# A change to a kernel

A Trainium2 kernel in raw Bass. Each change is traced through the code before it is run; then its result is given, and at the end why.

## The inputs

From the reference program:

~~~python
D_MODEL = 1024
BATCH = 1
SEQ = 512
DEPTH = 1
DEC_BATCH = 1
DEC_SEQ = 64
PAST_LEN = 512
CHUNK = 64
HEAD_DIM = 64
SWA_HEADS = 8
SWA_KV_HEADS = 2
SWA_GROUP = SWA_HEADS // SWA_KV_HEADS
WINDOW = 128
WINDOW_CHUNKS = WINDOW // CHUNK
SB_HEADS = 8
SB_BLOCK = 128
N_BUCKETS = 32
MAX_DISTANCE = 128
D_FF = 4 * D_MODEL
EPS = 1e-6
NEG_INF = -1e30
SWA_Q = SWA_HEADS * HEAD_DIM
SWA_KV = SWA_KV_HEADS * HEAD_DIM
SB_W = SB_HEADS * HEAD_DIM
D_IN = SWA_Q + 2 * SWA_KV + 3 * SB_W + 2 * D_MODEL
SPLITS = (SWA_Q, SWA_Q + SWA_KV, SWA_Q + 2 * SWA_KV, SWA_Q + 2 * SWA_KV + SB_W,
          SWA_Q + 2 * SWA_KV + 2 * SB_W, SWA_Q + 2 * SWA_KV + 3 * SB_W)
kernel_name = "streaming_swa_sink_stickbreak_hybrid_step"
_drawn_inputs = setup_inputs
def setup_inputs(seed: int = 0) -> dict:
    key = jax.random.key(seed)
    ks = jax.random.split(key, 20)
    f = jnp.float32
    def nrm(k, shape, scale):
        return jax.random.normal(k, shape, f) * scale
    swa_cache = min(WINDOW, PAST_LEN)
    return {
        "x_prompt": nrm(ks[0], (BATCH, SEQ, D_MODEL), 1.0),
        "x_sample": nrm(ks[1], (DEC_BATCH, DEC_SEQ, D_MODEL), 1.0),
        "cache_swa_k": nrm(ks[2], (DEPTH, DEC_BATCH, swa_cache, SWA_KV_HEADS, HEAD_DIM), 1.0),
        "cache_swa_v": nrm(ks[3], (DEPTH, DEC_BATCH, swa_cache, SWA_KV_HEADS, HEAD_DIM), 1.0),
        "cache_sb_k": nrm(ks[4], (DEPTH, DEC_BATCH, PAST_LEN, SB_HEADS, HEAD_DIM), 1.0),
        "cache_sb_v": nrm(ks[5], (DEPTH, DEC_BATCH, PAST_LEN, SB_HEADS, HEAD_DIM), 1.0),
        "rel_bias_table": nrm(ks[6], (N_BUCKETS, SWA_HEADS), 0.1),
        "g_norm1": 1.0 + nrm(ks[7], (DEPTH, D_MODEL), 0.05),
        "w_in": nrm(ks[8], (DEPTH, D_MODEL, D_IN), D_MODEL ** -0.5),
        "swa_sinks": nrm(ks[9], (DEPTH, SWA_HEADS), 0.5),
        "w_proj_a": nrm(ks[10], (DEPTH, SWA_Q, D_MODEL), SWA_Q ** -0.5),
        "w_proj_b": nrm(ks[11], (DEPTH, SB_W, D_MODEL), SB_W ** -0.5),
        "w_out": nrm(ks[12], (DEPTH, D_MODEL, D_MODEL), D_MODEL ** -0.5),
        "g_norm2": 1.0 + nrm(ks[13], (DEPTH, D_MODEL), 0.05),
        "w_up": nrm(ks[14], (DEPTH, D_MODEL, D_FF), D_MODEL ** -0.5),
        "w_down": nrm(ks[15], (DEPTH, D_FF, D_MODEL), D_FF ** -0.5),
        "g_final": 1.0 + nrm(ks[16], (D_MODEL,), 0.05),
    }
def setup_inputs(seed=0):
    import zlib
    import numpy as np
    out = dict(_drawn_inputs(seed))
    spreads = {}
    factors = {'cache_sb_k': 2.857, 'rel_bias_table': 8.0, 'swa_sinks': 8.0}
    for name, (base, spread) in spreads.items():
        noise = np.random.default_rng([zlib.crc32(name.encode()), seed]).standard_normal(out[name].shape)
        drawn = base * np.exp(spread * noise) if base else spread * noise
        out[name] = __import__('jax').numpy.asarray(drawn.astype(out[name].dtype))
    for name, factor in factors.items():
        out[name] = (out[name] * factor).astype(out[name].dtype)
    return out
~~~

## The kernel

This version passes the check below. Parts that the changes do not touch are left out, as marked.

~~~python
from contextlib import ExitStack
import numpy as np
import concourse.bass as bass
from concourse import mybir
F32 = mybir.dt.float32
F32R = mybir.dt.float32r
BF16 = mybir.dt.bfloat16
I32 = mybir.dt.int32
ALU = mybir.AluOpType
ACT = mybir.ActivationFunctionType
P = 128
D = 1024
KT = D // P
SEQ, NEW = 512, 64
TOK = SEQ + NEW
HALF = TOK // 2
TT = SEQ // P
PAST, WIN, CH = 512, 128, 64
HD, SBH, SWH, KVH = 64, 8, 8, 2
# ... lines 20 to 22 left out
NEG = -1e30
SIGN = -2 ** 31
QKV = 18
QA, KA, VA, QB, KB, VB = 0, 4, 5, 6, 10, 14
GATES = QKV * P
NB, RELS = 32, 384
# ... lines 29 to 31 left out
def width(t):
    return P if t < TT else NEW
def build(nc, x_prompt, x_sample, cache_swa_k, cache_swa_v, cache_sb_k, cache_sb_v, rel_table, g1, w_in, sinks,
          w_pa, w_pb, w_out, g2, w_up, w_down, gf, consts, onehot, y_prompt, y_sample, p_swa_k, p_swa_v,
          p_sb_k, p_sb_v, s_swa_k, s_swa_v, s_sb_k, s_sb_v):
    with ExitStack() as ctx:
        def sem(name):
            return ctx.enter_context(nc.semaphore(name))
        base = -(-nc.sbuf_base // 64) * 64
        def at(name, shape, dt, off):
            return nc.alloc_sbuf_tensor_at(name, shape, dt, offset=base + off)
# ... lines 43 to 48 left out
        w_hi = keep("w_hi", [P, 4, KT, P], F32R)
        w_lo = keep("w_lo", [P, 4, KT, P], F32R)
        raw = keep("raw", [P, 2, KT, 2 * P])
        a_hi = keep("a_hi", [P, KT, TOK], F32R)
        a_lo = keep("a_lo", [P, KT, TOK], F32R)
        xoff = top[0]
        xT = keep("xT", [P, KT, TOK])
        rms = keep("rms", [P, TOK])
        ident = keep("ident", [P, P])
# ... lines 58 to 64 left out
        nsink = keep("nsink", [P, SWH])
# ... lines 66 to 74 left out
        def work(name, shape, off, dt=F32):
            return at(name, shape, dt, wk + off)
        qkvT = work("qkvT", [P, QKV, TOK], 0)
        sp_hi = work("sp_hi", [P, SBW], 32256, F32R)
        sp_lo = work("sp_lo", [P, SBW], 37888, F32R)
        oa_hi = work("oa_hi", [P, 4, TOK], 43520, F32R)
        oa_lo = work("oa_lo", [P, 4, TOK], 43520 + 9216, F32R)
        gate = work("gate", [P, KT, TOK], 43520)
        m_a = work("m_a", [P, KT, TOK], 61952)
        ob_hi = work("ob_hi", [P, 4, TOK], 80384, F32R)
        ob_lo = work("ob_lo", [P, 4, TOK], 80384 + 9216, F32R)
        sp = work("sp", [P, SBW], 8192)
        cV = work("cV", [P, 4, 512], 0)
        k_st = work("k_st", [P, SEQ], 0)
        q_st = work("q_st", [P, SEQ], 2048)
# ... lines 90 to 97 stand in the diff
        s_sw = work("s_sw", [P, 2, 2, 2 * P], 70144)
# ... lines 99 to 105 stand in the diff
        oneh = work("oneh", [NB, RELS], 97024)
        table = work("table", [NB, SWH], 99072)
        x_rows = work("x_rows", [P, TT + 1, D], 61952)
        junk = work("junk", [P, D], 82432)
        rrep = work("rrep", [P, TT + 1, P], 86528)
        cst = work("cst", [P, 448], 89088)
        grow = work("grow", [2 * KT, P], 99200)
# ... lines 113 to 120 left out
        gf_b = work("gf_b", [P, D], 73472)
        rrep2 = work("rrep2", [P, TT + 1, P], 77568)
        pan = ctx.enter_context(nc.psum_tensor("pan", [P, 2, 2, 512], F32))
        att = ctx.enter_context(nc.psum_tensor("att", [P, 4, 512], F32))
        x_spill = nc.dram_tensor("x_spill", [P, KT, TOK], F32, kind="Internal").ap()
        toep = nc.dram_tensor("toep", [SWH, P, RELS], F32, kind="Internal").ap()
        raw_in = [sem("raw_in0"), sem("raw_in1")]
        w_hi_ready, w_lo_ready = sem("w_hi_ready"), sem("w_lo_ready")
        tile_out = sem("tile_out")
        tile_taken = sem("tile_taken")
        x_in = [sem(f"x_in{t}") for t in range(TT + 1)]
        const_in = sem("const_in")
        consts_ready = sem("consts_ready")
        gcol_out, gcol_ready = sem("gcol_out"), sem("gcol_ready")
        xT_out, xT_ready, h_hi_ready, h_ready = sem("xT_out"), sem("xT_ready"), sem("h_hi_ready"), sem("h_ready")
# ... lines 136 to 142 stand in the diff
        negm_ready, snk_ready, exp_ready, den_ready, rden_ready = sem("negm_ready"), sem("snk_ready"), sem("exp_ready"), sem("den_ready"), sem("rden_ready")
        p_ready, pT_out, pT_ready, swo_out, swo_hi, swo_taken = sem("p_ready"), sem("pT_out"), sem("pT_ready"), sem("swo_out"), sem("swo_hi"), sem("swo_taken")
        rows_out, vrows_ready, krows_ready = sem("rows_out"), sem("vrows_ready"), sem("krows_ready")
# ... lines 146 to 152 stand in the diff
        sq_ready, sq_added, h2_hi_ready, h2_ready = sem("sq_ready"), sem("sq_added"), sem("h2_hi_ready"), sem("h2_ready")
        uf_ready, u_hi_ready, u_ready = sem("uf_ready"), sem("u_hi_ready"), sem("u_ready")
        xo_out, xo_ready, gf_in, y_ready_v, y_ready_a = sem("xo_out"), sem("xo_ready"), sem("gf_in"), sem("y_ready_v"), sem("y_ready_a")
        zero_ready = sem("zero_ready")
        stored = sem("stored")
        def sw_cols(t):
            return slice(0, WIN + NEW) if t == TT else slice(P, 2 * P) if t == 0 else slice(0, 2 * P)
# ... lines 160 to 167 left out
        def first_panel(b):
            return b * 4 + 2
        def slot4(j):
            return (j + 2) % 4
# ... lines 172 to 174 left out
        PROMPT_KB = {0: (0, 0, 0, 512), 1: (2, 1024, 128, 384), 2: (1, 512, 256, 256), 3: (1, 768, 256, 256)}
        SAMPLE_KB = {0: (0, 0), 1: (0, 256), 2: (1, 512), 3: (1, 768), 4: (2, 1024)}
        PROMPT_ORDER, SAMPLE_ORDER = "BCA", "CBA"
        SW_ORDER = [TT, 0, 1, 2, 3]
        block = ctx.enter_context(nc.Block())
        @block.sync
        def _(sp_):
# ... lines 182 to 228 left out
            for rows, prompt, sample in ((kR, p_sb_k, s_sb_k), (vR, p_sb_v, s_sb_v)):
                sp_.dma_start(prompt.rearrange("(t p) n -> p t n", p=P), rows[:, 0:TT, :]).then_inc(stored, 16)
                sp_.dma_start(sample, rows[0:NEW, TT, :]).then_inc(stored, 16)
# ... lines 232 to 236 left out
            load(1, 21, wide(w_out, 0), 40)
            load(0, 22, wide(w_out, 1), 42)
            sp_.wait_ge(sbo_taken, 10)
# ... lines 240 to 245 stand in the diff
                                           [:, 4 * h:4 * h + 4, bass.ts(c * 4 + d, 256)]), c * 16 + 48 + 2 * d)
                for d in range(4):
# ... lines 248 to 255 stand in the diff
            sp_.wait_ge(y_ready_v, 3)
            sp_.dma_start(y_sample, x_out[0:NEW, TT, :]).then_inc(stored, 16)
# ... lines 258 to 269 stand in the diff
                                        w_hi[:, slot, :, :].bitcast(F32), ALU.subtract).then_inc(w_lo_ready, 1)
            split(0, 0, 0, 1)
            split(1, 0, 1, 2)
            with pool.Fori(0, 7) as b:
                for j in range(4):
                    split(slot4(j), 1 - j // 2, j % 2, first_panel(b) + j + 1)
# ... lines 276 to 281 left out
            with pool.Fori(9, BODIES) as b:
                for j in range(4):
                    split(slot4(j), 1 - j // 2, j % 2, first_panel(b) + j + 1)
        @block.scalar
        def _(act):
            def round_w(panel, j, loads):
                act.wait_ge(raw_in[1 - j // 2], loads * 32)
# ... lines 289 to 296 stand in the diff
                act.wait_ge(x_in[t], 16)
# ... lines 298 to 305 stand in the diff
            act.wait_ge(gcol_ready, 1)
            for k in range(KT):
                act.wait_ge(xT_ready, k + 1)
                nc.scalar.activation(a_hi[:, k, :], xT[:, k, :], ACT.Copy, scale=gcol[:, k:k + 1]).then_inc(h_hi_ready, 1)
            act.wait_ge(mean_ready, 1)
            nc.scalar.activation(rtok[:, 0:TT + 1], ss[:, 0:TT + 1], ACT.Sqrt).then_inc(root_ready, 1)
            act.preload_act_table_set("natural_log_exp_and_others")
# ... lines 313 to 322 stand in the diff
                        return i * 10 + (5 * q + n)
                    def exps(n):
                        w, r = width(SW_ORDER[n]), (5 * q + n) % 2
                        ks = sw_cols(SW_ORDER[n])
# ... lines 327 to 331 left out
                    def take_pT(n):
                        t, r = SW_ORDER[n], (5 * q + n) % 2
                        act.wait_ge(pT_out, g(n) + 1)
                        if t == TT:
                            for kb, kn in ((0, P), (1, NEW)):
                                last = nc.scalar.activation(pT[0:kn, r, 2 * kb:2 * kb + 2, 0:NEW],
                                                            att[0:kn, 2, kb * 256:kb * 256 + 256].rearrange("p (e n) -> p e n", e=2)[:, :, 0:NEW], ACT.Copy)
                        else:
# ... lines 340 to 378 stand in the diff
                    act.wait_ge(nabs_ready, u * 3 + n + 1)
                    nc.scalar.activation(sp[:, cs], sp[:, cs], ACT.Exp).then_inc(e_ready, 1)
                    if n:
                        ln(u, n - 1, order, wid)
                ln(u, 2, order, wid)
            def ln(u, n, order, wid):
                cs = slice(BANK[order[n]], BANK[order[n]] + wid[order[n]])
                act.wait_ge(e_ready, u * 3 + n + 1)
                nc.scalar.activation(sp[:, cs], sp[:, cs], ACT.Ln, bias=1.0).then_inc(l_ready, 1)
# ... lines 388 to 421 left out
            for n in range(KT):
                act.wait_ge(mf_ready, n + 1)
                nc.scalar.activation(a_hi[:, proj_tile(n), :], mg[:, n % 2, 1, :], ACT.Copy).then_inc(m_hi_ready, 1)
                if n % 2:
                    round_next(9, n // 2)
            for n in range(KT):
                act.wait_ge(tile_taken, 2 * (first_panel(10) + n) + 2)
                nc.scalar.activation(h_hi[:, n, :], xT[:, n, :], ACT.Copy, scale=gcol[:, KT + n:KT + n + 1]).then_inc(h2_hi_ready, 1)
                act.wait_ge(sq_added, n + 1)
                nc.scalar.activation(sq[:, n % 2, :], xT[:, n, :], ACT.Square).then_inc(sq_ready, 1)
                round_next(10 + n // 4, n % 4)
            def root(n):
                act.wait_ge(mean_ready, n)
# ... lines 435 to 445 stand in the diff
                with act.Fori(0, 2) as i:
                    for j in range(4):
# ... lines 448 to 453 stand in the diff
                act.wait_ge(tile_taken, 2 * (first_panel(26) + n) + 2)
                if n >= 2:
                    act.wait_ge(sq_added, 10 + n)
# ... lines 457 to 459 left out
            for t in (1, 3):
                nc.scalar.activation(x_out[:, t, :], x_out[:, t, :], ACT.Copy, scale=rtok[:, t:t + 1]).then_inc(y_ready_a, 1)
        @block.vector
        def _(dve):
            dve.wait_ge(const_in, 6 * 16)
# ... lines 465 to 491 left out
            def token_rms(n, spread=True):
# ... lines 493 to 495 left out
                if spread:
                    out = (rrep, rrep2)[n - 1]
                    nc.vector.tensor_copy(out[:], rtok[:, 0:TT + 1].unsqueeze(2).to_broadcast([P, TT + 1, P])).then_inc(rrep_ready, 1)
# ... lines 499 to 502 left out
            nc.vector.tensor_scalar(ss[:, 0:TT + 1], ss[:, 0:TT + 1], 1.0 / D, EPS, ALU.mult, ALU.add).then_inc(mean_ready, 1)
            token_rms(1)
            def take_qkv(panel, tile, buf):
                dve.wait_ge(tile_out, 2 * panel + 2)
                nc.vector.scalar_tensor_tensor(out=halves(qkvT[:, tile, :]), in0=pan_out(buf), scalar=qscale_of(tile),
# ... lines 508 to 539 stand in the diff
                    def scores(n):
                        t, r = SW_ORDER[n], (5 * q + n) % 2
                        w, ks = width(t), sw_cols(t)
                        dve.wait_ge(sc_out, g(n) + 1)
# ... lines 544 to 550 stand in the diff
                        ns = nsink[0:w, bass.ds(i * 4 + 2 * q, 2)]
                        nc.vector.scalar_tensor_tensor(out=negm[0:w, r, :], in0=mx[0:w, r, :], scalar=-1.0, in1=ns,
                                                       op0=ALU.mult, op1=ALU.min).then_inc(negm_ready, 1)
                        dve.wait_ge(negm_ready, g(n) + 1)
                        nc.vector.tensor_tensor(snk[0:w, r, :], negm[0:w, r, :], ns, ALU.subtract).then_inc(snk_ready, 1)
                    def norm(n):
                        t, r = SW_ORDER[n], (5 * q + n) % 2
                        w, ks = width(t), sw_cols(t)
                        dve.wait_ge(exp_ready, g(n) + 1)
                        nc.vector.tensor_tensor(den[0:w, r, :], den[0:w, r, :], snk[0:w, r, :], ALU.add).then_inc(den_ready, 1)
                        dve.wait_ge(den_ready, g(n) + 1)
                        nc.vector.reciprocal(rden[0:w, r, :], den[0:w, r, :]).then_inc(rden_ready, 1)
                        dve.wait_ge(rden_ready, g(n) + 1)
# ... lines 564 to 571 stand in the diff
                            last = nc.vector.tensor_tensor(oa_lo[e * HD:(e + 1) * HD, i * 2 + q, c0:c0 + w],
# ... lines 573 to 603 stand in the diff
                    cs = slice(BANK[bank], BANK[bank] + w)
                    dve.wait_ge(z_out, u * 3 + (n + 1))
                    nc.vector.tensor_scalar(sp[:, cs].bitcast(I32), att[:, BANK[bank] // 512, 0:w].bitcast(I32), SIGN, None,
                                            ALU.bitwise_or).then_inc(nabs_ready, 1)
                for n, bank in enumerate(order):
                    w = wid[bank]
                    cs = slice(BANK[bank], BANK[bank] + w)
                    dve.wait_ge(l_ready, u * 3 + (n + 1))
                    nc.vector.scalar_tensor_tensor(out=sp[:, cs], in0=att[:, BANK[bank] // 512, 0:w], scalar=0.0, in1=sp[:, cs],
                                                   op0=ALU.max, op1=ALU.add).then_inc(sp_ready, 1)
# ... lines 614 to 618 left out
            for u in range(2):
                sb_sums(u, SAMPLE_ORDER, SAMPLE_W)
                for n in range(4 * u, 4 * u + 4):
                    dve.wait_ge(tile_out, 2 * first_panel(4) + n + 1)
                    nc.vector.tensor_copy(halves(m_a[:, proj_tile(n), :]), pan_out(n % 2)).then_inc(tile_taken, 1)
# ... lines 624 to 639 stand in the diff
                        dve.wait_ge(sbo_hi, u + 1)
                        nc.vector.tensor_tensor(ob_lo[q * HD:(q + 1) * HD, i, 0:SEQ], att[0:HD, 3, :],
                                                ob_hi[q * HD:(q + 1) * HD, i, 0:SEQ].bitcast(F32), ALU.subtract).then_inc(sbo_taken, 1)
            def m_low(n):
                dve.wait_ge(m_hi_ready, n + 1)
                nc.vector.tensor_tensor(a_lo[:, proj_tile(n), :], mg[:, n % 2, 1, :], a_hi[:, proj_tile(n), :].bitcast(F32),
                                        ALU.subtract).then_inc(m_ready, 1)
            dve.wait_ge(ma_gated, KT)
            dve.wait_ge(gate_ready, 2 * KT)
            for n in range(KT):
                dve.wait_ge(tile_out, 2 * first_panel(9) + n + 1)
# ... lines 651 to 717 left out
        def _(pe):
            def mm3(out, wh, wl, xh, xl, first, last):
                for n, (w, x) in enumerate(((wh, xh), (wh, xl), (wl, xh))):
                    for h in range(2):
                        got = nc.tensor.matmul(out[:, h, 0:HALF], w, x[:, h * HALF:(h + 1) * HALF],
                                               start=first and n == 0, stop=last and n == 2)
                return got
            def panel(number, slot, buf, hi, lo, ks=range(KT), part=(0, KT), ready=None, taken=True):
                if part[0] == 0:
                    pe.wait_ge(w_lo_ready, number + 1)
                    if taken:
                        pe.wait_ge(tile_taken, 2 * number - 2)
                for n in range(*part):
                    k = ks[n]
                    if ready:
                        pe.wait_ge(ready[0], ready[1] + n + 1)
# ... lines 734 to 744 stand in the diff
            nc.tensor.matmul(att[0:SWH, 3, 0:RELS], table[:], oneh[:], start=True, stop=True).then_inc(frow_out, 1)
            pe.wait_ge(consts_ready, 1)
            nc.tensor.transpose(att[:, 2, 0:2 * KT], grow[:], ident[0:2 * KT, 0:2 * KT]).then_inc(gcol_out, 1)
            for k in range(KT):
                for t in range(TT + 1):
                    n = width(t)
                    if k == 0:
                        pe.wait_ge(x_in[t], 16)
                    if t == 0 and k == 1:
                        pe.wait_ge(frow_ready, 1)
# ... lines 755 to 757 left out
                    got = nc.tensor.transpose(att_wide(k % 2)[:, t * P:t * P + n], x_rows[0:n, t, k * P:(k + 1) * P], ident[0:n, 0:n])
                got.then_inc(xT_out, 1)
            panel(0, 0, 0, a_hi, a_lo, ready=(h_ready, 0), taken=False)
            def spread_rms(n, rep):
                pe.wait_ge(rrep_ready, n)
                for t in range(TT + 1):
                    w = width(t)
                    got = nc.tensor.matmul(att_wide(0)[:, t * P:t * P + w], rep[0:w, t, :], ident[0:w, 0:w], start=True, stop=True)
                got.then_inc(rms_out, 1)
            pe.wait_ge(xT_ready, KT)
# ... lines 768 to 775 stand in the diff
            for t in range(TT):
                nc.tensor.transpose(att[:, 0, t * P:(t + 1) * P], qkvT[:, VA, t * P:(t + 1) * P], ident[:])
            nc.tensor.transpose(att[0:NEW, 1, 0:P], qkvT[:, VA, SEQ:TOK], ident[:])
# ... lines 779 to 786 stand in the diff
                    def scores(n):
# ... lines 788 to 798 stand in the diff
                    def transpose_p(n):
                        t, r = SW_ORDER[n], (5 * q + n) % 2
                        w = width(t)
# ... lines 802 to 804 left out
                        for kb, _, kn in key_blocks(t):
                            for e in range(2):
                                c = (2 * kb + e) * P
                                got = nc.tensor.transpose(att[0:kn, 2, c:c + w], s_sw[0:w, r, e, kb * P:kb * P + kn], ident[0:w, 0:w])
                        got.then_inc(pT_out, 1)
                    def values(n):
                        t, r = SW_ORDER[n], (5 * q + n) % 2
                        w, blocks = width(t), key_blocks(t)
                        pe.wait_ge(pT_ready, g(n) + 1)
                        if g(n):
# ... lines 815 to 824 stand in the diff
                    transpose_p(0)
                    scores(2)
# ... lines 827 to 830 left out
                    part(1, (0, 4))
# ... lines 832 to 834 left out
                    transpose_p(3)
                    part(1, (4, KT))
# ... lines 837 to 862 stand in the diff
                rows = slice(u * HD, (u + 1) * HD)
                acc(att[:, 2, 0:4 * NEW], ident_b[:], smask[:], start=True)
                for h in range(4):
                    got = acc(att[0:NEW, 2, h * NEW:(h + 1) * NEW], qkvT[rows, KB + h, SEQ:TOK], qkvT[rows, QB + h, SEQ:TOK], stop=h == 3)
                got.then_inc(z_out, 1)
                for kbs in ((2, 3), (0, 1)):
                    for kb in kbs:
                        bank, c = SAMPLE_KB[kb]
                        for h in range(4):
                            got = acc(att[:, bank, c % 512 + h * NEW:c % 512 + (h + 1) * NEW], cKT[rows, h, kb * P:(kb + 1) * P],
                                      qkvT[rows, QB + h, SEQ:TOK], start=kb % 2 == 0 and h == 0, stop=kb % 2 == 1 and h == 3)
                    got.then_inc(z_out, 1)
            def tails(u, order, banks):
                for n, bank in enumerate(order):
                    pe.wait_ge(sp_split, u * 3 + (n + 1))
                    for out, terms in banks[bank]:
                        for m, (matrix, lo, c, w) in enumerate(terms):
                            for part in (sp_hi, sp_lo):
                                got = acc(out[:, lo:lo + w], matrix[:], part[:, c:c + w], stop=m == len(terms) - 1 and part is sp_lo)
                    got.then_inc(tail_out, 1)
            sample_tails = {bank: [] for bank in "ABC"}
            for kb in (4, 3, 2, 1, 0):
                bank, c = SAMPLE_KB[kb]
# ... lines 886 to 888 left out
            for kb in (3, 2, 1, 0):
                bank, c, q0, w = PROMPT_KB[kb]
                prompt_tails["ABC"[bank]].append((att[:, bank, c % 512:c % 512 + w],
                                                  [(suffix if k2 == kb else neg_ones, PROMPT_KB[k2][2] - q0, PROMPT_KB[k2][1], PROMPT_KB[k2][3])
                                                   for k2 in range(kb, 4)]))
            for u in range(2):
# ... lines 895 to 900 stand in the diff
                half_panel(18 + 2 * u, 0, slot4(2 * u), oa_hi, oa_lo)
                half_panel(18 + 2 * u, 1, slot4(2 * u), oa_hi, oa_lo)
                half_panel(19 + 2 * u, 0, slot4(2 * u + 1), oa_hi, oa_lo)
                tails(u, SAMPLE_ORDER, sample_tails)
                half_panel(19 + 2 * u, 1, slot4(2 * u + 1), oa_hi, oa_lo)
                pe.wait_ge(a_ready, 3 * u + 3)
                if u:
                    pe.wait_ge(sbo_taken, u)
                for h in range(4):
                    c = (2 * h + u) * HD
                    for kb in range(5):
                        v = vR[:, TT, c:c + HD] if kb == 4 else cV[:, kb, c:c + HD]
                        k0 = SAMPLE_KB[kb][1] + h * NEW
                        got = nc.tensor.matmul(att[0:HD, 3, h * NEW:(h + 1) * NEW], v, sp[:, k0:k0 + NEW], start=kb == 0, stop=kb == 4)
# ... lines 915 to 929 left out
            with pe.Fori(0, 4) as i:
                pe.wait_ge(sb_staged, i + 1)
                for q in range(2):
# ... lines 933 to 935 left out
                    number = first_panel(i + 5) + 2 * q
                    panel(number, slot4(2 * q), 0, a_hi, a_lo)
                    panel(number + 1, slot4(2 * q + 1), 1, a_hi, a_lo, part=(0, 4))
                    tails(u, PROMPT_ORDER, prompt_tails)
# ... lines 940 to 953 stand in the diff
                panel(first_panel(11) + j, slot4(j), j % 2, a_hi, a_lo)
            def feature_sums(n):
                for t in range(TT + 1):
                    w = width(t)
                    got = nc.tensor.matmul(att[0:w, 0, t:t + 1], sq_sum[:, t * P:t * P + w], ones1[:], start=True, stop=True)
                got.then_inc(ss_out, 1)
# ... lines 960 to 1026 left out
~~~

## The check

Each version is built for the chip and then run in the instruction-level simulator with its race detector on. The run must end, and the outputs must be finite and agree with the reference within bounds. A version can fail by a data race, a semaphore race, a deadlock, NaN or inf, wrong values, a read of memory that it has not written, or a refusal by the build. The simulator fills memory that was never written with NaN and refuses most reads of bytes that still belong to an earlier tile. The race detector takes semaphore waits and drains, with what follows from them, as order. Queue order serves between TensorE's matmuls and transposes, except in the row-tile case below; on another engine it does not order a compute instruction's write after an earlier compute instruction's read, whatever the distance. It also counts as data races, when nothing orders them, two engines on one PSUM bank and 32-partition quadrant, reads included; two matmuls from different row tiles of one tiling mode into one bank and quadrant; and two Pool instructions in which different Q7 cores both read or both write the same 16 partitions, the cores being counted from each operand's start partition. A wait on an engine's compute instruction covers its earlier compute instructions. Most reads of SBUF or PSUM bytes last written under another tensor's name are refused, padding included.

## Change 1, to the kernel above

~~~diff
--- before.py
+++ after.py
@@ -90,8 +90,7 @@
         v_st = work("v_st", [P, TT, P], 4096)
         vR = at("vR", [P, TT + 1, 512], F32, xoff)
         cKT = at("cKT", [P, 4, PAST], F32, xoff + 10240)
-        qa_st = at("qa_st", [HD, 4, TOK], F32, xoff + 4096)
-        b_st = at("b_st", [P, 4, 2 * P], F32, xoff)
+        qa_odd = at("qa_odd", [HD, 4, TOK], F32, xoff)
         kR = work("kR", [P, TT + 1, 512], 80384)
         ckR = work("ckR", [P, 4, 512], 90624)
         bias = work("bias", [P, SWH, 2 * P], 61952)
@@ -99,7 +98,6 @@
         pT = work("pT", [P, 2, 4, P], 74240)
         ka_st = work("ka_st", [HD, KVH, KEYS], 80384)
         vaR = work("vaR", [P, 6, P], 86016)
-        va_st = work("va_st", [P, 6, HD], 91904)
         kaR = work("kaR", [P, 2, P], 93440)
         ckaR = work("ckaR", [P, P], 94464)
         frow = work("frow", [SWH, RELS], 94976)
@@ -136,7 +134,7 @@
         ss_ready, ss_out, mean_ready, root_ready, rtok_ready = sem("ss_ready"), sem("ss_out"), sem("mean_ready"), sem("root_ready"), sem("rtok_ready")
         rrep_ready, rms_out, rms_ready = sem("rrep_ready"), sem("rms_out"), sem("rms_ready")
         spilled = sem("spilled")
-        frow_out, frow_ready, toep_out, bias_in, bias_ready = sem("frow_out"), sem("frow_ready"), sem("toep_out"), sem("bias_in"), sem("bias_ready")
+        frow_out, frow_ready, toep_out, bias_in = sem("frow_out"), sem("frow_ready"), sem("toep_out"), sem("bias_in")
         ca_in = sem("ca_in")
         va_out, va_rows = sem("va_out"), sem("va_rows")
         sw_staged, sc_out, max_ready = sem("sw_staged"), sem("sc_out"), sem("max_ready")
@@ -146,7 +144,7 @@
         csb_in, ckT_out, ckT_ready = sem("csb_in"), sem("ckT_out"), sem("ckT_ready")
         z_out, nabs_ready, e_ready, l_ready = sem("z_out"), sem("nabs_ready"), sem("e_ready"), sem("l_ready")
         sp_ready, sp_hi_ready, sp_split, tail_out, a_ready = sem("sp_ready"), sem("sp_hi_ready"), sem("sp_split"), sem("tail_out"), sem("a_ready")
-        sbo_out, sbo_hi, sbo_taken, sb_staged = sem("sbo_out"), sem("sbo_hi"), sem("sbo_taken"), sem("sb_staged")
+        sbo_out, sbo_hi, sbo_taken, sb_staged, v_staged = sem("sbo_out"), sem("sbo_hi"), sem("sbo_taken"), sem("sb_staged"), sem("v_staged")
         gate_ready, ma_gated = sem("gate_ready"), sem("ma_gated")
         mf_ready, m_hi_ready, m_ready = sem("mf_ready"), sem("m_hi_ready"), sem("m_ready")
         x_back = sem("x_back")
@@ -240,6 +238,8 @@
             sp_.dma_start(xT[:], x_spill).then_inc(x_back, 16)
             load(1, 23, wide(w_out, 2), 44)
             load(0, 24, wide(w_out, 3), 46)
+            sp_.wait_ge(m_ready, KT)
+            sp_.dma_start(gf_b[:], gf.unsqueeze(0).to_broadcast([P, D])).then_inc(gf_in, 16)
             with sp_.Fori(0, 4) as c:
                 for d in range(4):
                     load(1 - d % 2, None, (lambda h, c=c, d=d: w_up.rearrange("(k p) n -> p k n", p=P)
@@ -248,8 +248,6 @@
                     load(1 - d % 2, None, (lambda h, c=c, d=d: w_down.rearrange("(c k p) n -> c p k n", p=P, k=KT)
                                            [bass.ds(c, 1), :, 4 * h:4 * h + 4, d * 256:(d + 1) * 256]
                                            .rearrange("c p k n -> (c p) k n")), c * 16 + 56 + 2 * d)
-            sp_.wait_ge(m_ready, KT)
-            sp_.dma_start(gf_b[:], gf.unsqueeze(0).to_broadcast([P, D])).then_inc(gf_in, 16)
             for t in range(TT):
                 sp_.wait_ge((y_ready_v, y_ready_a)[t % 2], t // 2 + 1)
                 sp_.dma_start(y_prompt[t * P:(t + 1) * P, :], x_out[:, t, :]).then_inc(stored, 16)
@@ -258,12 +256,6 @@
             sp_.wait_ge(stored, (6 + 4 + TT + 1) * 16)
         @block.gpsimd
         def _(pool):
-            pool.dma_start(cst[:], consts).then_inc(const_in, 16)
-            pool.dma_start(grow[0:KT, :], g1.rearrange("(k p) -> k p", p=P)).then_inc(const_in, 16)
-            pool.dma_start(grow[KT:2 * KT, :], g2.rearrange("(k p) -> k p", p=P)).then_inc(const_in, 16)
-            pool.dma_start(oneh[:], onehot).then_inc(const_in, 16)
-            pool.dma_start(table[:], rel_table).then_inc(const_in, 16)
-            pool.dma_start(nsink[:], sinks.unsqueeze(0).to_broadcast([P, SWH])).then_inc(const_in, 16)
             def split(slot, rs, j, ready):
                 pool.wait_ge(w_hi_ready, ready)
                 nc.gpsimd.tensor_tensor(w_lo[:, slot, :, :], raw[:, rs, :, j * P:(j + 1) * P],
@@ -289,8 +281,20 @@
                 act.wait_ge(tile_out, 2 * panel - 6)
                 nc.scalar.activation(w_hi[:, slot4(j), :, :], raw[:, 1 - j // 2, :, (j % 2) * P:(j % 2 + 1) * P],
                                      ACT.Copy).then_inc(w_hi_ready, 1)
+            def round_at(n):
+                act.wait_ge(raw_in[n // 2 % 2], (n // 4 + 1) * 32)
+                act.wait_ge(tile_out, 2 * n - 6)
+                nc.scalar.activation(w_hi[:, n % 4, :, :], raw[:, n // 2 % 2, :, (n % 2) * P:(n % 2 + 1) * P], ACT.Copy).then_inc(w_hi_ready, 1)
             def round_next(b, j):
                 round_w(first_panel(b) + 4 + j, j, b + 2 + (j // 2))
+            act.dma_start(table[:], rel_table).then_inc(const_in, 16)
+            act.dma_start(oneh[:], onehot).then_inc(const_in, 16)
+            act.dma_start(cst[:], consts).then_inc(const_in, 16)
+            act.dma_start(grow[0:KT, :], g1.rearrange("(k p) -> k p", p=P)).then_inc(const_in, 16)
+            act.dma_start(grow[KT:2 * KT, :], g2.rearrange("(k p) -> k p", p=P)).then_inc(const_in, 16)
+            act.dma_start(nsink[:], sinks.unsqueeze(0).to_broadcast([P, SWH])).then_inc(const_in, 16)
+            act.wait_ge(frow_out, 1)
+            nc.scalar.activation(frow[:], att[0:SWH, 3, 0:RELS], ACT.Copy).then_inc(frow_ready, 1)
             act.wait_ge(zero_ready, 1)
             for t in range(TT + 1):
                 n = width(t)
@@ -298,8 +302,6 @@
                 if t:
                     act.wait_ge(ss_ready, t)
                 nc.scalar.activation(junk[0:n, :], x_rows[0:n, t, :], ACT.Square, accum_out=ss[0:n, t:t + 1]).then_inc(ss_ready, 1)
-            act.wait_ge(frow_out, 1)
-            nc.scalar.activation(frow[:], att[0:SWH, 3, 0:RELS], ACT.Copy).then_inc(frow_ready, 1)
             act.wait_ge(raw_in[0], 32)
             for j in range(2):
                 nc.scalar.activation(w_hi[:, j, :, :], raw[:, 0, :, j * P:(j + 1) * P], ACT.Copy).then_inc(w_hi_ready, 1)
@@ -313,10 +315,8 @@
             act.wait_ge(raw_in[1], 32)
             for j in range(2):
                 nc.scalar.activation(w_hi[:, 2 + j, :, :], raw[:, 1, :, j * P:(j + 1) * P], ACT.Copy).then_inc(w_hi_ready, 1)
-            for j in range(2, 4):
-                round_w(first_panel(0) + j, j, 2)
-            for j in range(4):
-                round_next(0, j)
+            for n in range(4, 11):
+                round_at(n)
             for i in range(2):
                 for q in range(2):
                     def g(n):
@@ -340,39 +340,29 @@
                             lo = 256 if t == 0 else 0
                             last = nc.scalar.activation(pT[:, r, lo // P:, :].rearrange("p a n -> p (a n)"), att[:, 2, lo:], ACT.Copy)
                         last.then_inc(pT_ready, 1)
-                    def o_hi(n):
-                        w, r, c0 = width(SW_ORDER[n]), (5 * q + n) % 2, SW_ORDER[n] * P
-                        act.wait_ge(swo_out, g(n) + 1)
-                        for e in range(2):
-                            last = nc.scalar.activation(oa_hi[e * HD:(e + 1) * HD, i * 2 + q, c0:c0 + w],
-                                                        att[0:HD, 3, e * P:e * P + w], ACT.Copy)
-                        last.then_inc(swo_hi, 1)
+                    m = 7 + 4 * i + 2 * q
                     exps(0)
                     exps(1)
-                    round_next(i + 1, 2 * q)
+                    round_at(m + 4)
                     take_pT(0)
+                    take_pT(1)
                     exps(2)
-                    o_hi(0)
-                    take_pT(1)
                     exps(3)
-                    o_hi(1)
                     take_pT(2)
+                    take_pT(3)
                     exps(4)
-                    o_hi(2)
-                    take_pT(3)
-                    round_next(i + 1, 2 * q + 1)
-                    o_hi(3)
+                    round_at(m + 5)
                     take_pT(4)
-                    o_hi(4)
+            for n in range(19, 21):
+                round_at(n)
             for j in range(4):
-                round_next(3, j)
+                act.wait_ge(ckT_out, j + 1)
+                nc.scalar.activation(cKT[:, j, :], att[:, 2 + j % 2, :], ACT.Copy).then_inc(ckT_ready, 1)
+            round_at(21)
             for t in range(TT + 1):
                 n = width(t)
-                act.wait_ge(rows_out, 2 * t + 1)
-                nc.scalar.activation(vR[0:n, t, :], att[0:n, (2 * t) % 4, :], ACT.Copy).then_inc(vrows_ready, 1)
-            for j in range(4):
-                act.wait_ge(ckT_out, j + 1)
-                nc.scalar.activation(cKT[:, j, :], att[:, (2 + j) % 4, :], ACT.Copy).then_inc(ckT_ready, 1)
+                act.wait_ge(rows_out, TT + 2 + t)
+                nc.scalar.activation(vR[0:n, t, :], att[0:n, t % 2, :], ACT.Copy).then_inc(vrows_ready, 1)
             def sb_logs(u, order, wid):
                 for n, bank in enumerate(order):
                     cs = slice(BANK[bank], BANK[bank] + wid[bank])
@@ -435,11 +425,12 @@
                 nc.scalar.activation(rtok[:, 0:TT + 1], ss[:, 0:TT + 1], ACT.Sqrt).then_inc(root_ready, 1)
             def up_body(c, i, norm=False):
                 for j in range(4):
+                    round_next(c * 4 + i + 12, j)
                     if norm and j == 0:
                         root(2)
                     act.wait_ge(uf_ready, c * 8 + i * 4 + (j + 1))
                     nc.scalar.activation(a_hi[:, i * 4 + j, :], up_f[:, j % 2, :], ACT.Copy).then_inc(u_hi_ready, 1)
-                    round_next(c * 4 + i + 12, j)
+            act.preload_act_table(ACT.Sqrt)
             up_body(0, 0, norm=True)
             up_body(0, 1)
             with act.Fori(0, 3) as c:
@@ -448,6 +439,7 @@
                         round_next(c * 4 + i + 14, j)
                 with act.Fori(0, 2) as i:
                     up_body(c + 1, i)
+            act.preload_act_table(ACT.Sqrt)
             for n in range(KT):
                 if n < 4:
                     round_next(26, n)
@@ -508,32 +500,30 @@
                                                in1=halves(rms[:]), op0=ALU.mult, op1=ALU.mult).then_inc(tile_taken, 2)
             def qscale_of(tile):
                 return qscale[:, bass.ds(tile, 1)] if not isinstance(tile, int) else qscale[:, tile:tile + 1]
-            for n in range(6):
+            for n in range(4):
                 take_qkv(n, n, n % 2)
+            dve.wait_ge(spilled, 16)
+            nc.vector.tensor_copy(qa_odd[:], qkvT[HD:P, QA:QA + 4, :])
+            nc.vector.memset(vR[NEW:P, TT, :], 0.0)
+            take_qkv(KA, KA, 0)
+            for n in range(KVH):
+                src = qkvT[n * HD:(n + 1) * HD, KA, :]
+                nc.vector.tensor_copy(ka_st[:, n, 0:SEQ], src[:, 0:SEQ])
+                nc.vector.tensor_copy(ka_st[:, n, SEQ + WIN:], src[:, SEQ:TOK])
+            dve.wait_ge(bias_in, 16)
+            nc.vector.memset(bias[0:CH, :, WIN + CH:], NEG)
+            nc.vector.memset(bias[CH:P, :, 0:CH], NEG)
+            take_qkv(VA, VA, 1)
+            take_qkv(6, 6, 0)
             dve.wait_ge(va_out, 1)
-            nc.vector.tensor_copy(vaR[:, 0:TT, :].rearrange("p t n -> p (t n)"), att[:, 0, :]).then_inc(va_rows, 1)
+            for n in range(KVH):
+                last = nc.vector.tensor_copy(ka_st[:, n, SEQ:SEQ + WIN], att[n * HD:(n + 1) * HD, 1, 3 * P:4 * P])
+            last.then_inc(sw_staged, 1)
             nc.vector.tensor_copy(vaR[0:NEW, TT + 1, :], att[0:NEW, 1, 0:P]).then_inc(va_rows, 1)
             nc.vector.tensor_copy(kaR[:, 0, :], att[:, 1, P:2 * P]).then_inc(va_rows, 1)
             nc.vector.tensor_copy(kaR[0:NEW, 1, :], att[0:NEW, 1, 2 * P:3 * P]).then_inc(va_rows, 1)
-            for n in range(KVH):
-                src = qkvT[n * HD:(n + 1) * HD, KA, :]
-                nc.vector.tensor_copy(ka_st[:, n, 0:SEQ], src[:, 0:SEQ])
-                nc.vector.tensor_copy(ka_st[:, n, SEQ:SEQ + WIN], att[n * HD:(n + 1) * HD, 1, 3 * P:4 * P])
-                nc.vector.tensor_copy(ka_st[:, n, SEQ + WIN:], src[:, SEQ:TOK])
-            dve.wait_ge(bias_in, 16)
-            nc.vector.memset(bias[0:CH, :, WIN + CH:], NEG)
-            nc.vector.memset(bias[CH:P, :, 0:CH], NEG).then_inc(bias_ready, 1)
-            dve.wait_ge(bias_ready, 1)
-            dve.wait_ge(spilled, 16)
-            nc.vector.memset(vR[NEW:P, TT, :], 0.0)
+            nc.vector.tensor_copy(vaR[:, 0:TT, :].rearrange("p t n -> p (t n)"), att[:, 0, :]).then_inc(va_rows, 1)
             for i in range(2):
-                for e in range(2):
-                    nc.vector.tensor_copy(qa_st[:].rearrange("p (q e) t -> p q e t", e=2)[:, :, e, :],
-                                          qkvT[e * HD:(e + 1) * HD, 2 * i:2 * i + 2, :])
-                nc.vector.tensor_copy(va_st[:, 0:TT + 1, :], vaR[:, 0:TT + 1, i * HD:(i + 1) * HD])
-                nc.vector.tensor_copy(va_st[0:NEW, TT + 1, :], vaR[0:NEW, TT + 1, i * HD:(i + 1) * HD])
-                nc.vector.tensor_copy(b_st[:], bias[:, bass.ts(i, 4), :]).then_inc(sw_staged, 1)
-                dve.wait_ge(sw_staged, i + 1)
                 for q in range(2):
                     def g(n):
                         return i * 10 + (5 * q + n)
@@ -544,7 +534,7 @@
                         for e in range(2):
                             last = nc.vector.tensor_tensor_reduce(
                                 out=s_sw[0:w, r, e, ks], in0=att[0:w, r, e * 256 + ks.start:e * 256 + ks.stop],
-                                in1=b_st[0:w, 2 * q + e, ks], scale=1.0, scalar=NEG, op0=ALU.add, op1=ALU.max,
+                                in1=bias[0:w, 4 * i + 2 * q + e, ks], scale=1.0, scalar=NEG, op0=ALU.add, op1=ALU.max,
                                 accum_out=mx[0:w, r, e:e + 1])
                         last.then_inc(max_ready, 1)
                         dve.wait_ge(max_ready, g(n) + 1)
@@ -564,8 +554,12 @@
                         for e in range(2):
                             last = nc.vector.tensor_scalar(s_sw[0:w, r, e, ks], s_sw[0:w, r, e, ks], rden[0:w, r, e:e + 1], None, ALU.mult)
                         last.then_inc(p_ready, 1)
-                    def o_low(n):
-                        w, r, c0 = width(SW_ORDER[n]), (5 * q + n) % 2, SW_ORDER[n] * P
+                    def outputs(n):
+                        w, c0 = width(SW_ORDER[n]), SW_ORDER[n] * P
+                        dve.wait_ge(swo_out, g(n) + 1)
+                        for e in range(2):
+                            last = nc.vector.tensor_copy(oa_hi[e * HD:(e + 1) * HD, i * 2 + q, c0:c0 + w], att[0:HD, 3, e * P:e * P + w])
+                        last.then_inc(swo_hi, 1)
                         dve.wait_ge(swo_hi, g(n) + 1)
                         for e in range(2):
                             cols = oa_hi[e * HD:(e + 1) * HD, i * 2 + q, c0:c0 + w]
@@ -573,31 +567,33 @@
                                                            att[0:HD, 3, e * P:e * P + w], cols.bitcast(F32), ALU.subtract)
                         last.then_inc(swo_taken, 1)
                     def panel(j):
-                        take_qkv(first_panel(i + 1) + 2 * q + j, i * 4 + (6 + 2 * q + j), j)
+                        n = 7 + 4 * i + 2 * q + j
+                        take_qkv(n, n, n % 2)
                     scores(0)
                     scores(1)
                     norm(0)
                     norm(1)
                     panel(0)
                     scores(2)
-                    o_low(0)
+                    outputs(0)
                     scores(3)
                     norm(2)
-                    o_low(1)
+                    outputs(1)
                     norm(3)
                     scores(4)
-                    o_low(2)
+                    outputs(2)
                     norm(4)
                     panel(1)
-                    o_low(3)
-                    o_low(4)
-            for j in range(4):
-                take_qkv(14 + j, 14 + j, j % 2)
+                    outputs(3)
+                    outputs(4)
+            for n in range(15, QKV - 1):
+                take_qkv(n, n, n % 2)
             dve.wait_ge(stored, 6 * 16)
             for t in range(TT + 1):
                 n = width(t)
-                dve.wait_ge(rows_out, 2 * t + 2)
-                nc.vector.tensor_copy(kR[0:n, t, :], att[0:n, (2 * t + 1) % 4, :]).then_inc(krows_ready, 1)
+                dve.wait_ge(rows_out, t + 1)
+                nc.vector.tensor_copy(kR[0:n, t, :], att[0:n, t % 2, :]).then_inc(krows_ready, 1)
+            take_qkv(QKV - 1, QKV - 1, (QKV - 1) % 2)
             def sb_sums(u, order, wid):
                 for n, bank in enumerate(order):
                     w = wid[bank]
@@ -624,16 +620,20 @@
                 dve.wait_ge(sbo_hi, u + 1)
                 nc.vector.tensor_tensor(ob_lo[u * HD:(u + 1) * HD, :, SEQ:TOK], att[0:HD, 3, 0:4 * NEW].rearrange("p (h n) -> p h n", h=4),
                                         ob_hi[u * HD:(u + 1) * HD, :, SEQ:TOK].bitcast(F32), ALU.subtract).then_inc(sbo_taken, 1)
+            def stage(i):
+                nc.vector.tensor_copy(k_st[:], qkvT[:, i + KB, 0:SEQ])
+                nc.vector.tensor_copy(q_st[:], qkvT[:, i + QB, 0:SEQ]).then_inc(sb_staged, 1)
+            stage(0)
             for part in range(2):
                 with dve.Fori(2 * part, 2 * part + 2) as i:
-                    nc.vector.tensor_copy(k_st[:], qkvT[:, i + KB, 0:SEQ])
-                    nc.vector.tensor_copy(q_st[:], qkvT[:, i + QB, 0:SEQ])
-                    nc.vector.tensor_copy(v_st[:], vR[:, 0:TT, bass.ts(i, P)]).then_inc(sb_staged, 1)
+                    nc.vector.tensor_copy(v_st[:], vR[:, 0:TT, bass.ts(i, P)]).then_inc(v_staged, 1)
                     if part:
                         dve.wait_ge(ma_gated, i * 4 - 4)
                     for q in range(2):
                         u = i * 2 + (2 + q)
                         sb_sums(u, PROMPT_ORDER, PROMPT_W)
+                        if q:
+                            stage((i + 1) % 4)
                         for j in range(2 * q, 2 * q + 2):
                             dve.wait_ge(tile_out, 2 * (first_panel(i + 5) + j) + 2)
                             nc.vector.tensor_tensor(halves(gate[:, (i - 2 * part) * 4 + j, :]), pan_out(j % 2), halves(rms[:]), ALU.mult).then_inc(tile_taken, 2)
@@ -734,11 +734,13 @@
                     got = mm3(pan[:, buf, :, :], w_hi[:, slot, k, :], w_lo[:, slot, k, :], hi[:, k, :], lo[:, k, :], n == 0, n == KT - 1)
                 if part[1] == KT:
                     got.then_inc(tile_out, 2)
-            def half_panel(number, c2, slot, hi, lo):
+            def half_panel(number, c2, slot, hi, lo, last=None):
                 if c2 == 0:
                     pe.wait_ge(w_lo_ready, number + 1)
                 pe.wait_ge(tile_taken, 2 * number - 1 + c2)
                 for k in range(4):
+                    if last and k == 3:
+                        pe.wait_ge(*last)
                     got = mm3(pan[:, c2, :, :], w_hi[:, slot, 4 * c2 + k, :], w_lo[:, slot, 4 * c2 + k, :], hi[:, k, :], lo[:, k, :], k == 0, k == 3)
                 got.then_inc(tile_out, 1)
             pe.wait_ge(const_in, 6 * 16)
@@ -768,8 +770,8 @@
             pe.wait_ge(h_hi_ready, KT)
             spread_rms(1, rrep)
             panel(1, 1, 1, a_hi, a_lo, taken=False)
-            for j in range(4):
-                panel(2 + j, slot4(j), j % 2, a_hi, a_lo)
+            for n in range(2, 7):
+                panel(n, n % 4, n % 2, a_hi, a_lo)
             pe.wait_ge(tile_taken, 12)
             pe.wait_ge(rms_ready, 1)
             pe.wait_ge(ca_in, 32)
@@ -779,8 +781,9 @@
             nc.tensor.transpose(att[:, 1, P:2 * P], qkvT[:, KA, SEQ - P:SEQ], ident[:])
             nc.tensor.transpose(att[0:NEW, 1, 2 * P:3 * P], qkvT[:, KA, SEQ:TOK], ident[:])
             nc.tensor.transpose(att[:, 1, 3 * P:4 * P], ckaR[:], ident[:]).then_inc(va_out, 1)
+            pe.wait_ge(va_rows, 3)
+            pe.wait_ge(sw_staged, 1)
             for i in range(2):
-                pe.wait_ge(sw_staged, i + 1)
                 for q in range(2):
                     def g(n):
                         return i * 10 + (5 * q + n)
@@ -788,11 +791,13 @@
                         t, r = SW_ORDER[n], (5 * q + n) % 2
                         w, ks = width(t), sw_cols(t)
                         k0 = SEQ if t == TT else 0 if t == 0 else (t - 1) * P
+                        if g(n) == 0:
+                            pe.wait_ge(va_rows, 4)
                         if n >= 2:
                             pe.wait_ge(max_ready, g(n) - 1)
                         for e in range(2):
                             got = nc.tensor.matmul(att[0:w, r, e * 256 + ks.start:e * 256 + ks.stop],
-                                                   qa_st[:, 2 * q + e, t * P:t * P + w], ka_st[:, i, k0:k0 + ks.stop - ks.start], start=True, stop=True)
+                                                   (qkvT[0:HD], qa_odd)[e][:, 2 * i + q, t * P:t * P + w], ka_st[:, i, k0:k0 + ks.stop - ks.start], start=True, stop=True)
                         got.then_inc(sc_out, 1)
                     def key_blocks(t):
                         return [(0, TT, P), (1, TT + 1, NEW)] if t == TT else [(1, 0, P)] if t == 0 else [(0, t - 1, P), (1, t, P)]
@@ -815,10 +820,11 @@
                             pe.wait_ge(swo_taken, g(n))
                         for m, (kb, vt, kn) in enumerate(blocks):
                             got = nc.tensor.matmul(att[0:HD, 3, 0:256].rearrange("p (e n) -> p e n", e=2)[:, :, 0:w],
-                                                   va_st[0:kn, vt, :], pT[0:kn, r, 2 * kb:2 * kb + 2, 0:w], start=m == 0, stop=m == len(blocks) - 1)
+                                                   vaR[0:kn, vt, i * HD:(i + 1) * HD], pT[0:kn, r, 2 * kb:2 * kb + 2, 0:w], start=m == 0, stop=m == len(blocks) - 1)
                         got.then_inc(swo_out, 1)
                     def part(j, ks):
-                        panel(first_panel(i + 1) + 2 * q + j, slot4(2 * q + j), j, a_hi, a_lo, part=ks)
+                        n = 7 + 4 * i + 2 * q + j
+                        panel(n, n % 4, n % 2, a_hi, a_lo, part=ks)
                     scores(0)
                     scores(1)
                     part(0, (0, KT))
@@ -837,26 +843,33 @@
                     values(3)
                     transpose_p(4)
                     values(4)
-            for j in range(4):
-                panel(14 + j, slot4(j), j % 2, a_hi, a_lo)
-            pe.wait_ge(tile_taken, 36)
+            for n in range(15, QKV - 1):
+                panel(n, n % 4, n % 2, a_hi, a_lo)
+            def rows(first, t, bank):
+                n = width(t)
+                for f in range(4):
+                    got = nc.tensor.transpose(att[0:n, bank, f * P:(f + 1) * P], qkvT[:, first + f, t * P:t * P + n], ident[:])
+                got.then_inc(rows_out, 1)
+            pe.wait_ge(tile_taken, 2 * VB)
             pe.wait_ge(swo_taken, 20)
             for t in range(TT + 1):
-                n = width(t)
+                if t >= 2:
+                    pe.wait_ge(krows_ready, t - 1)
+                rows(KB, t, t % 2)
+            pe.wait_ge(csb_in, 32)
+            for j in range(4):
+                if j >= 2:
+                    pe.wait_ge(ckT_ready, j - 1)
+                for k in range(4):
+                    got = nc.tensor.transpose(att[:, 2 + j % 2, k * P:(k + 1) * P], ckR[:, k, j * P:(j + 1) * P], ident[:])
+                got.then_inc(ckT_out, 1)
+            panel(QKV - 1, (QKV - 1) % 4, (QKV - 1) % 2, a_hi, a_lo)
+            pe.wait_ge(tile_taken, 2 * QKV)
+            pe.wait_ge(krows_ready, TT + 1)
+            for t in range(TT + 1):
                 if t >= 2:
                     pe.wait_ge(vrows_ready, t - 1)
-                    pe.wait_ge(krows_ready, t - 1)
-                for m, first in enumerate((VB, KB)):
-                    for f in range(4):
-                        got = nc.tensor.transpose(att[0:n, (2 * t + m) % 4, f * P:(f + 1) * P], qkvT[:, first + f, t * P:t * P + n], ident[:])
-                    got.then_inc(rows_out, 1)
-            pe.wait_ge(csb_in, 32)
-            pe.wait_ge(vrows_ready, TT + 1)
-            pe.wait_ge(krows_ready, TT + 1)
-            for j in range(4):
-                for k in range(4):
-                    got = nc.tensor.transpose(att[:, (2 + j) % 4, k * P:(k + 1) * P], ckR[:, k, j * P:(j + 1) * P], ident[:])
-                got.then_inc(ckT_out, 1)
+                rows(VB, t, t % 2)
             def acc(out, lhsT, rhs, start=False, stop=False):
                 return nc.tensor.matmul(out, lhsT, rhs, start=start, stop=stop, skip_group_check=True)
             def sample_scores(u):
@@ -895,6 +908,7 @@
                 if u == 0:
                     pe.wait_ge(ckT_ready, 4)
                     pe.wait_ge(consts_ready, 2)
+                    pe.wait_ge(vrows_ready, TT + 1)
                 else:
                     pe.wait_ge(a_ready, 3)
                 sample_scores(u)
@@ -940,14 +954,15 @@
                     panel(number + 1, slot4(2 * q + 1), 1, a_hi, a_lo, part=(4, KT))
                     pe.wait_ge(a_ready, u * 3 + 3)
                     pe.wait_ge(sbo_taken, u)
+                    pe.wait_ge(v_staged, i + 1)
                     for kb in range(TT):
                         c, q0 = PROMPT_KB[kb][1] + (P if kb == 3 else 0), kb * P
                         got = acc(att[0:HD, 3, q0:SEQ], v_st[:, kb, q * HD:(q + 1) * HD], sp[:, c:c + SEQ - q0], start=kb == 0, stop=kb == TT - 1)
                     got.then_inc(sbo_out, 1)
-            pe.wait_ge(sbo_taken, 10)
+            pe.wait_ge(sbo_taken, 8)
             for n in range(KT):
-                half_panel(first_panel(9) + n // 2, n % 2, slot4(n // 2), ob_hi, ob_lo)
-            pe.wait_ge(tile_taken, 2 * first_panel(10))
+                half_panel(first_panel(9) + n // 2, n % 2, slot4(n // 2), ob_hi, ob_lo, last=(sbo_taken, 10) if n == 0 else None)
+            pe.wait_ge(tile_taken, 2 * first_panel(10) - 1)
             for j in range(4):
                 panel(first_panel(10) + j, slot4(j), j % 2, a_hi, a_lo, ks=[proj_tile(n) for n in range(KT)], ready=(m_ready, 0) if j == 0 else None)
             for j in range(4):
~~~

### Trace

1. Hunks in order.
- SBUF: `qa_st`, `b_st` and `va_st` go; `qa_odd` [64,4,576] arrives at xoff.
- Semaphores: `bias_ready` goes, `v_staged` arrives.
- Sync: the `gf_b` load moves before the w_up loads.
- Constant DMAs move from Pool to the scalar queue, and the `frow` evacuation moves up.
- Scalar: `round_at` for panels 4..21; `o_hi` removed; `cKT` copies before `vR`, with att banks 2/3 and 0/1; `round_next` before `uf_ready`; two Sqrt preloads.
- Vector: new takes order, staging spread between takes, `outputs` does hi and lo, `stage`, `v_staged`.
- PE: `half_panel(last=)`, panels 2..6 early, scores from `qkvT[0:HD]`/`qa_odd`, values from `vaR`, rows split in KB and VB passes, and the tail waits 8, 10 and `2*first_panel(10)-1`.

2. Space. `qa_odd` takes 4*576*4 = 9216 bytes on partitions 0..63, over `xT` and `vR` (10240 bytes). The early `vR[NEW:P, TT, :]` memset touches bytes 8192..10240 on partitions 64..127 only, so it is disjoint from `qa_odd`. Scalar writes `vR` later, behind `rows_out`, which follows all score matmuls in PE order. `cKT` starts at 10240. No overlap remains.

3. Weights. For n=4, `round_at` uses raw slot 0, loads 2, slot 0 and `tile_out` 2. For n=10: raw 1, loads 3, slot 2, `tile_out` 14, which is panel 6, issued before the loop. In the loop m=7,9,11,13 gives panels 11..18; then 19, 20, 21. Takes: 0..3, 4, 5, 6, 7..14, 15, 16, 17. PE runs the same order. The numbers agree.

4. Does Pool's lost work break startup? The six DMAs still give `const_in` 96. The scalar queue may issue DMAs, and the source dtype of `consts` is not printed. `frow` needs only `frow_out`, and PE asks `frow_ready` at k=1. No cycle shows.

5. Vector staging: is the first copy ordered after its producer? Loop end:
`take_qkv(3, 3, 1)` writes `qkvT[:, 3, :]` and raises `tile_taken` to 8. Next come `dve.wait_ge(spilled, 16)` and `tensor_copy(qa_odd[:], qkvT[HD:P, QA:QA + 4, :])`, which reads tile 3. The wait counts the x spill DMA. Its issue lines are left out, so whether it follows `tile_taken` 8 is not shown. This place stays open.

6. The same question for KA, with all lines printed:
`take_qkv(KA, KA, 0)` is a wait on `tile_out` 10 followed by a `scalar_tensor_tensor` writing `qkvT[:, 4, :]`, raising `tile_taken` to 10. Directly behind it stands `nc.vector.tensor_copy(ka_st[:, n, 0:SEQ], src[:, 0:SEQ])`, with `src = qkvT[n*HD:(n+1)*HD, KA, :]`. Between the write and this read there is no wait and no drain. The wait on `tile_out` 10 precedes the write. PE's panel 4 had waited only for `tile_taken` 6, so it could not cover take 4 anyway.
In the old order, the KA copies stood behind `dve.wait_ge(va_out, 1)`. That PE work waits `tile_taken` 12, which covers takes 0..5. The diff moves the copies ahead of it.
Does Vector queue order close this? The Trainium skill's Vector engine page says the DRAIN between ops does not make a same-engine read-after-write safe: with no semaphore, a `tensor_copy` reads the tail of the just-written tile stale. Here 576 columns are written, and the second copy takes columns 512..575, exactly the tail. The detector counts waits and drains as order, and exempts only TensorE's queue. So this is an unordered write and read of SBUF on every schedule.

7. Is the removed `bias_ready` wait also a loss? The two bias memsets precede `take_qkv(VA)`, whose increment brings `tile_taken` to 12. PE waits for 12 before `va_out`, and Vector waits `va_out`. Later `sc_out` also follows `sw_staged` 1. That closes the bias read.

8. PSUM at the va section: `ka_st` and three row copies read bank 1, ending at `va_rows` 3; `vaR` reads bank 0 and gives `va_rows` 4. PE waits 3 and `sw_staged` 1, then `scores(0)` waits 4 before bank 0 is written. The stores that read `vaR` and `kaR` are in left-out lines, so whether they tolerate the new increment order is unseen.

9. With `o_hi` gone, `take_pT(2)` reuses `pT` slot 0. It waits for `pT_out` 3. Whether `values(0)` precedes `transpose_p(2)` on PE is in left-out lines; for n=4, `values(3)` is printed before `transpose_p(4)`. In `outputs`, `oa_hi` is written, `swo_hi` is waited for, then `oa_lo` is formed: that same-engine pair does carry its wait. `swo_taken` guards bank 3.

10. Rows. KB rows use banks 0/1 with `krows_ready` t-1. `cKT` transposes use banks 2/3 with `ckT_ready` j-1. VB rows wait `krows_ready` 5 and `tile_taken` 36; scalar waits 6+t, after KB's five increments. The sample section gains `vrows_ready` 5. The wait before the `cV` and `ckR` loads is left out.

11. Stick-breaking. `stage(i+1)` comes after `sb_sums` has waited for all three `z_out` of q=1, so PE has finished reading `k_st` and `q_st`. `v_st` is rewritten only after `sbo_hi` of the previous pair, and PE waits `v_staged` i+1. The last trip restages pair 0, unused.

12. Tail. `sbo_taken` 8 covers pairs 0..2; k=3 waits 10. Panel 42 uses buffer 0, last filled by half n=6, taken at 83 = 2*42-1; panel 43 waits 84. The `gf_b` load waits for `m_ready` 8, which needs none of the w_up loads behind it. In `up_body`, rounding 54 waits `tile_out` 102 before `root(2)`; whether PE finishes panel 50 without the root is in left-out lines.

13. Weighing. Step 6 is certain on the printed lines and is met early, before the attention loop; step 5 is probably a second instance of the same kind. The possible faults of steps 8, 9, 10 and 12 rest on unseen lines. The forecast is a data race on `qkvT` tile KA between the Vector take and the Vector copy to `ka_st`, or on tile 3 just before it.

Verdict before the run: it fails with a data race (chance of passing: 14 in 100).

### Result

The version failed with a data race.

~~~text
RaceCondition: Single-core race (core 0)
READ(qkvT_73) without proper synchronization with prior op WRITE(qkvT_73) which is DVE instruction #41, but this READ is only synchronized with DVE instructions through #40.
Prior Instruction I-1526 : DVE TensorScalarPtr out=[dt.float32@qkvT_73_set+1152:[[10368, 128], [1, 576]]] in=[dt.float32@pan_set:[[2048, 128], [512, 2], [1, 288]], dt.float32@qscale_63_set+2:[[18, 128], [1, 1]], dt.float32@rms_55_set:[[576, 128], [1, 576]]] op0=AluOpType.mult reverse0=False op1=AluOpType.mult reverse1=False apply_transpose=False is_tensor_scalar_addr=False is_scalar_tensor_tensor=True is_tensor_tensor_scan=False negate_second_output=False  update:S[tile_taken]+=2
Current Instruction I-1530 : DVE TensorCopy wait:S[spilled]>=16 out=[dt.float32@qa_odd_89_set:[[2304, 64], [1, 2304]]] in=[dt.float32@qkvT_73_set+663552:[[10368, 64], [1, 2304]]] 
~~~

## Trying a fix

Steps 5 and 6 found it. DVE instruction #41 is the take writing tile 3 (offset +1152, `tile_taken` += 2); the `qa_odd` read covers only #40. It needs `tile_taken` 8, and step 6's `ka_st` copies need 10, directly before the reads.

~~~diff
--- before.py
+++ after.py
@@ -504,7 +504,9 @@
                 take_qkv(n, n, n % 2)
             dve.wait_ge(spilled, 16)
+            dve.wait_ge(tile_taken, 8)
             nc.vector.tensor_copy(qa_odd[:], qkvT[HD:P, QA:QA + 4, :])
             nc.vector.memset(vR[NEW:P, TT, :], 0.0)
             take_qkv(KA, KA, 0)
+            dve.wait_ge(tile_taken, 10)
             for n in range(KVH):
                 src = qkvT[n * HD:(n + 1) * HD, KA, :]
~~~

Four takes raise `tile_taken` to 8 and the KA take to 10, so each wait covers exactly the writes read next and needs nothing from another engine beyond what the takes already had. No deadlock or space is added. The remaining risk is a hidden fault: PE now reads `qkvT` tiles 0 to 3 during all scores, and the `cV` load that overwrites them waits in left-out lines, as do the stores of `vaR`. Passing is more likely than not. Chance of passing: 77 in 100.

The patched version passed the check.

The pass confirms the missing order and that nothing else fails the check; the patched version was not run on a chip. "the take writing tile 3 (offset +1152" is false: 1152 = 2·576 is tile 2, and the take of tile 3, one instruction later, is uncovered too. The patch cures both copies, giving up any overlap of each with the takes before it. The wait for 10 was not tested alone.

## Why change 1 failed

The rule is the check's: waits and drains give order, and queue order outside TensorE does not. Before the change the staging copies stood behind `dve.wait_ge(va_out, 1)`, reached after PE's wait for `tile_taken` 12.

The order that reaches as far as the take of tile 1 likely comes from the take of tile 3. It waits for `tile_out` 8, and PE's panel 3 had itself waited for `tile_taken` 2·3-2 = 4, which covers takes 0 and 1 only. So the takes of tiles 2 and 3 are both open when `qa_odd` is filled.

Harm on a chip is unclear. The Trainium skill's Vector engine page says the DRAIN does not make a same-engine read-after-write safe, but one intervening Vector op removed the measured staleness. The take of tile 3 stands between the reported pair. Tile 3 itself has no op between, but the copy to `qa_odd` reads `qkvT` from partition 64 while the take's SBUF inputs start at partition 0. By the page's model such a change of quadrant holds the copy until the earlier Vector instructions have finished.

The trace in hindsight. The forecast of a data race was right. Step 6 decided it, through a sibling race: the KA take and the `ka_st` copies. The reported copy was met in step 5 but left open because the spill's issue lines are left out.

Step 13 names two places, KA and tile 3. Both lack their order, but neither is the place of the report: the message names tile 2.

Step 6 is false in "reads the tail of the just-written tile stale" as applied to "exactly the tail": the copy of columns 512 to 575 has the 0:SEQ copy between it and the take, and the page says one intervening Vector op removes the staleness. The missing order there remains true.

The message settles step 5: `spilled` is no cover for the last two takes. The patched version gives the KA copies their order with `tile_taken` 10, and its pass answers, in the simulator only, the doubts of steps 4, 8, 9, 10 and 12 that rested on left-out lines.

To carry over. When an instruction outside TensorE is moved forward, closer to its own engine's writes that it reads, list which writes the remaining waits cover, counting what the other engine had itself waited for. A wait on another event, such as a DMA, need not cover the engine's own latest writes.
